# A change to a kernel

A Trainium2 kernel in raw Bass. Each change is traced through the code before it is run; then its result is given, and at the end why.

## The inputs

From the reference program:

~~~python
D_MODEL = 1024
BATCH = 1
SEQ = 256
DEPTH = 2
GRID_W = 64
NA_HEADS = 8
NA_HEAD_DIM = 64
NA_WIDTH = NA_HEADS * NA_HEAD_DIM
NA_WIN_R = 8
NA_WIN_C = 16
DA_HEADS = 4
DA_HEAD_DIM = 64
DA_V_DIM = 2 * DA_HEAD_DIM
DA_WIDTH = DA_HEADS * DA_V_DIM
MIX_WIDTH = NA_WIDTH + DA_WIDTH
IN_COLS = 4 * NA_WIDTH + 4 * DA_WIDTH
Q_BLOCK = 128
T5_BUCKETS = 32
T5_MAX_EXACT = 8
T5_MAX_DIST = 128
NORM_EPS = 1e-6
SUBLN_EPS = 1e-5
N_A_LAYERS = DEPTH // 2
N_B_LAYERS = DEPTH - N_A_LAYERS
POOL_WINDOWS = (2, 4, 8, 16)
N_POOL_GROUPS = len(POOL_WINDOWS)
POOL_GROUP = D_MODEL // N_POOL_GROUPS
HEAD_DIM = 128
N_HEADS = D_MODEL // HEAD_DIM
MOBA_BLOCK = 256
MOBA_TOPK = 3
Q_CHUNK = 64
D_FF = ((8 * D_MODEL // 3 + 255) // 256) * 256
ROPE_THETA = 10000.0
EPS = 1e-6
N_SUBLAYERS = 3
N_MOD = 3 * N_SUBLAYERS
MACARON_WEIGHT = 0.5
_drawn_inputs = setup_inputs
def setup_inputs(seed=0):
    out = dict(first_inputs(seed))
    for name, value in second_inputs(seed + 1).items():
        if name != "x":
            out[name + "_2"] = value
    return out
def setup_inputs(seed=0):
    import zlib
    import numpy as np
    out = dict(_drawn_inputs(seed))
    spreads = {}
    factors = {'norm_g': 5.13,
     'na_rpb': 4.675,
     'subln_g': 8.0,
     'final_g': 4.998,
     'kv_norm_2': 5.571,
     'k_norm_2': 8.0,
     'q_norm_2': 8.0}
    for name, (base, spread) in spreads.items():
        noise = np.random.default_rng([zlib.crc32(name.encode()), seed]).standard_normal(out[name].shape)
        drawn = base * np.exp(spread * noise) if base else spread * noise
        out[name] = __import__('jax').numpy.asarray(drawn.astype(out[name].dtype))
    for name, factor in factors.items():
        out[name] = (out[name] * factor).astype(out[name].dtype)
    return out
~~~

## The kernel

This version passes the check below. Parts that the changes do not touch are left out, as marked.

~~~python
import math
from contextlib import ExitStack
import numpy as np
import concourse.bass as bass
from concourse import mybir
ALU = mybir.AluOpType
ACT = mybir.ActivationFunctionType
AX = mybir.AxisListType
F32 = mybir.dt.float32
F32R = mybir.dt.float32r
P = 128
D = 1024
T = 256
NT = T // P
KC = D // P
# ... lines 16 to 22 left out
NH, DH = 8, 128
# ... lines 24 to 29 left out
N_VEC = 20
QUIET = (("pool", ("up", 0, 1)), ("kv", ("up", 1, 0)))
ADA_RING = 4
ACT_T = {8: 0, 10: 1, **{4 * g + 2: g - 1 for g in range(3, NG)}}
K_MEAN, K_T = {7: 0, 12: 1}, {19: 0, 20: 1}
SUM_STEPS = (5, 7, 9, 11, 12, 14, 15, 18, 22, 29)
POOL_IN = (0, 5, 7, 9, 10, 11, 12, 13, 14, 15)
POOL_UP = (0, *range(5, 2 * NG, 2))
# ... lines 38 to 44 stand in the diff
ADA_BANK = 7
W_IN_ORDER = (2048, 2560, 3072, 0, 512, 1024, 3584, 1536)
IN_GROUPS = (("q", "b"), ("k", "b"), ("v", "b"), ("q", "a"), ("k", "a"), ("v", "a"), ("g", "b"), ("g", "a"))
class Signals:
    def __init__(self, ctx, nc, known):
        self.ctx, self.nc, self.known = ctx, nc, known
        self.sems, self.count, self.seen = {}, {}, {}
    def sem(self, kind):
        if kind not in self.sems:
            self.sems[kind] = self.ctx.enter_context(self.nc.semaphore(kind))
        return self.sems[kind]
    def inc(self, kind, *key):
        self.count[kind] = self.count.get(kind, 0) + 1
        assert (kind, key) not in self.seen, (kind, key)
        self.seen[kind, key] = self.count[kind]
        return self.sem(kind), 1
    def same(self, kind, key, other, other_key):
        self.seen[kind, key] = (other, self.seen[other, other_key])
    def at(self, kind, *key):
        assert not self.known or (kind, key) in self.known, (kind, key)
        value = self.known.get((kind, key), 1)
        if isinstance(value, tuple):
            kind, value = value
        return self.sem(kind), value
# ... lines 69 to 76 left out
    units, first = [], {}
    def column_groups(name, w, groups):
        first[name] = len(units)
# ... lines 80 to 84 left out
        first[name] = len(units)
# ... lines 86 to 89 left out
        column_groups(("up", layer, i), ffn_in[layer, i],
                      [((g * GC, (g + 1) * GC), (DFF + g * GC, DFF + (g + 1) * GC)) for g in range(NG)])
# ... lines 92 to 99 left out
    column_groups("kv", w_kv, [((c, c + 512),) for c in range(0, 2 * D, 512)])
# ... lines 101 to 118 left out
def program(nc, known, x_in, w_in, w_out, ffn_in, ffn_out, pool_w, w_kv, w_q, w_o, ada_w, kv_ada_w,
            norm_cols, ada_b_cols, c_cols, na_bias, t5_bias, lam_rows, sub_cols, qk_rows,
            pool_cols, rope, causal, window_weights, identity, out):
    units, first = weight_units(w_in, w_out, ffn_in, ffn_out, pool_w, w_kv, w_q, w_o)
# ... lines 123 to 143 left out
    for v, half in HALVES:
# ... lines 145 to 159 left out
    with ExitStack() as ctx:
        S = Signals(ctx, nc, known.get("signals", {}))
        job_bank, acc_bank = Banks(known.get("jobs", {})), Banks(known.get("accs", {}))
# ... lines 163 to 171 left out
        hn = sb("hn", [P, NT, D])
# ... lines 173 to 178 left out
        mods = sb("mods", [P, N_VEC, KC])
# ... lines 180 to 189 left out
        trig_w = sb("trig_w", [P, 2, NT, 4, DH // 2])
# ... lines 191 to 209 left out
        kvT = sb("kvT", [P, NH, T])
# ... lines 211 to 216 left out
        with ExitStack() as four:
            q2T = sb("q2T", [P, NH, T], where=four)
            qk = sb("qk", [P, NT, D], where=four)
            rot = sb("rot", [P, NT, D], where=four)
# ... lines 221 to 223 left out
            cross = sb("cross", [P, 512], where=four)
        ps = ctx.enter_context(nc.psum_tensor("ps", [P, 8, 512], F32))
# ... lines 226 to 239 left out
        def bank(b, n=1):
            return ps[:, b:b + n, :].rearrange("p b c -> p (b c)")
        def st(i, n=1):
            return stat[:, i:i + n]
        NORMS = {"a0": (0, None), "a1": (1, None), "f00": (3, (0, 1)), "pool": (4, (3, 4)),
                 "f01": (5, (6, 7)), "kv": (9, (9, 10)), "f10": (6, (11, 12)), "moba": (7, (14, 15)),
                 "f11": (8, (17, 18))}
        pool_units = set()
        for layer in range(DEPTH):
            pool_units |= {first["in", layer] + k for k in POOL_IN}
            pool_units |= {first["out", layer] + k for k in POOL_OUT}
            for i in range(2):
                pool_units |= {first["up", layer, i] + k for k in (*POOL_UP, *POOL_UP_FIRST.get((layer, i), ()))}
                pool_units |= {first["down", layer, i] + k for k in POOL_DOWN}
# ... lines 254 to 260 stand in the diff
        NA_PAIRS = HEADS_NA // 2
        NA_SCORES, NA_PT, NA_OUT = (21, 23, 25, 27), (24, 26, 28, 30), (25, 27, 29, 31)
        GATE_AT = {"b": group_end(6), "a": group_end(7)}
        YT_AT = {29: 0, 31: 1}
        def short_work(layer, s):
# ... lines 266 to 282 left out
        def mb_heads(c):
            return range(4 * c, 4 * c + 4)
# ... lines 285 to 301 left out
        def _(sp):
            sp.dma_start(x[:, 0, :], x_in[0:P, :]).then_inc(x_in_sem[0], 16)
            for u in range(NU):
# ... lines 305 to 315 left out
                if u == 2:
                    for to, src in consts:
                        sp.dma_start(to, src).then_inc(const_in, 16)
# ... lines 319 to 327 left out
            for t in range(NT):
                sp.wait_ge(*S.at("x_ready", "end", t))
# ... lines 330 to 336 left out
        def _(pool):
            pool.memset(minus_half[:], -0.5).then_inc(*S.inc("minus_half_ready"))
            pool.wait_ge(*S.at("minus_half_ready"))
            def rsqrt(at, n, *key):
                pool.wait_ge(*S.at("mean_ready", *key))
                pool.tensor_tensor(st(at, n), st(at, n), minus_half[:, 0:n], ALU.pow).then_inc(
                    *S.inc("rsqrt_ready", *key))
            def low(u):
                if u in pool_units and not (("w_lo_pool", (u,)) in S.seen):
                    pool.wait_ge(*S.at("w_hi_ready", u))
                    for c in range(0, UNIT, LOW_PIECE):
                        piece = slice(c, c + LOW_PIECE)
                        ins = pool.tensor_tensor(w_lo[:, u % RAW, piece], raw[:, u % RAW, piece],
                                                 w_hi[:, u % RING, piece].bitcast(F32), ALU.subtract)
                    ins.then_inc(*S.inc("w_lo_pool", u))
                    S.same("w_lo_ready", (u,), "w_lo_pool", (u,))
            def low_first(u):
                if u in shared_units:
                    pool.wait_ge(*S.at("w_hi_ready", u))
                    for c in range(0, UNIT // 2, LOW_PIECE):
                        piece = slice(c, c + LOW_PIECE)
                        ins = pool.tensor_tensor(w_lo[:, u % RAW, piece], raw[:, u % RAW, piece],
                                                 w_hi[:, u % RING, piece].bitcast(F32), ALU.subtract)
                    ins.then_inc(*S.inc("w_lo_first", u))
            def link(ins):
                n = S.count.get("pool_chain", 0)
                ins.then_inc(*S.inc("pool_chain", n))
                pool.wait_ge(S.sem("pool_chain"), n + 1)
            def rope_keys(g):
                pool.wait_ge(*S.at("kv_copied", g))
                pool.wait_ge(*S.at("trig_ready"))
                for t in range(NT):
                    src = qk[:, t, g * 512:(g + 1) * 512].rearrange("p (h d) -> p h d", d=DH)
                    dst = rot[:, t, g * 512:(g + 1) * 512].rearrange("p (h d) -> p h d", d=DH)
                    half = DH // 2
                    cw1, sw2, cw2, sw1 = (trig_w[:, 1, t, i, :].unsqueeze(1).broadcast_to([P, 4, half])
                                          for i in range(4))
                    x1, x2, o1, o2 = src[:, :, 0:half], src[:, :, half:DH], dst[:, :, 0:half], dst[:, :, half:DH]
                    if t or g:
                        pool.wait_ge(*S.at("roped", "k", g if t else 0, 0 if t else 1))
                    c1, c2 = cross[:, 0:256], cross[:, 256:512]
                    c1, c2 = (c.rearrange("p (h d) -> p h d", h=4) for c in (c1, c2))
# ... lines 379 to 386 left out
                    pool.tensor_tensor(dst, dst, st(48 + 8 * g + 4 * t, 4).unsqueeze(2).broadcast_to([P, 4, DH]),
                                       ALU.mult).then_inc(*S.inc("roped", "k", g, t))
# ... lines 389 to 416 left out
            low(first["pool"])
            low(first["up", 0, 1])
            rsqrt(1, 1, "pool", 1)
            rsqrt(0, 1, "f01", 0)
            low(first["up", 0, 1] + 1)
            low(first["up", 0, 1] + 2)
            rsqrt(1, 1, "f01", 1)
            low_parts(("up", 0, 1))
            low_parts(("down", 0, 1))
            norm("kv", first["kv"] - 1)
            for s in range(16):
                if column_fill(s):
                    low_parts("kv", column_fill(s))
                if s in K_MEAN:
                    rsqrt(48 + 8 * K_MEAN[s], 2 * 4, "k", K_MEAN[s])
                    rope_keys(K_MEAN[s])
            low_parts(("up", 1, 0))
            low_parts(("down", 1, 0))
# ... lines 435 to 450 stand in the diff
        @block.scalar
        def _(act):
            done = [0]
            def fill(upto):
                while done[0] <= min(upto, NU - 1):
                    u = done[0]
                    act.wait_ge(raw_in[u % RAW], raw_value(u))
                    if u >= RING:
                        act.wait_ge(*S.at("unit_used", u - RING))
                    act.activation(w_hi[:, u % RING, :], raw[:, u % RAW, :], ACT.Copy).then_inc(
                        *S.inc("w_hi_ready", u))
                    done[0] += 1
            def norm_stat(name, t, squares=hn):
                act.wait_ge(*S.at("x_ready", name, t))
                act.activation(squares[:, t, :], x[:, t, :], ACT.Square, accum_out=st(t)).then_inc(
                    *S.inc("squares_ready", name, t))
            def norm_scale(name, t, into=hn):
                act.wait_ge(*S.at("rsqrt_ready", name, t))
                act.wait_ge(*S.at("squares_ready", name, t))
                act.activation(into[:, t, :], x[:, t, :], ACT.Copy, scale=st(t)).then_inc(
                    *S.inc("x_hat_ready", name, t))
            def high_part(name, t, half, kind="xT_done"):
# ... lines 473 to 475 left out
                act.activation(hi[:, :, t * P:(t + 1) * P], bank(b).rearrange("p (k c) -> p k c", k=4),
                               ACT.Copy).then_inc(*S.inc("h_hi_ready", name, t, half))
# ... lines 478 to 496 left out
            def norm(name, last, front=norm_front):
# ... lines 498 to 505 left out
                if shift is not None:
                    act.wait_ge(*S.at("mod_ready", NORMS[name][1][1]))
# ... lines 508 to 514 left out
            def copy_pT(into, b, width, *key):
                act.wait_ge(*S.at("pT_done", *key))
                act.activation(into, bank(b)[:, 0:width], ACT.Copy).then_inc(*S.inc("pT_ready", *key))
            def row_copy(name, into=row):
                for half in range(2):
                    b = job_bank["row", name, half]
                    act.wait_ge(*S.at("row_done", name, half))
                    act.activation(into[:, half * 512:half * 512 + 512], bank(b), ACT.Copy).then_inc(
                        *S.inc("row_ready", name, half))
            def exps(s, w, rs, *key):
                for t in range(NT):
                    ins = act.activation(pr1[:, w, t, :], lg1[:, s, t, :], ACT.Exp, bias=st(rs + 2 + t), scale=-1.0,
                                         accum_out=st(rs + t))
# ... lines 528 to 534 left out
            for into, src in first_consts:
                act.dma_start(into, src).then_inc(first_in, 16)
            act.wait_ge(*S.at("minus_half_ready"))
            act.activation(row[:, 0:1], minus_half[:, 0:1], ACT.Exp).then_inc(*S.inc("tables_loaded"))
            def encoder_work(layer, s):
                for what, i in short_work(layer, s):
# ... lines 541 to 562 left out
                    elif what == "na_scores":
                        for h in (2 * i, 2 * i + 1):
                            act.wait_ge(*S.at("row_max_ready", "na", layer, h))
                            load_bias(heads_one.index((layer, "na", h)) + BIASES)
                            exps(h % 2, h % 4, na_stat(h), "na", layer, h)
                    elif what == "da_scores":
                        for m in range(2):
                            act.wait_ge(*S.at("row_max_ready", "da", layer, i, m))
# ... lines 571 to 573 left out
            for layer in range(DEPTH):
# ... lines 575 to 583 left out
                for s in range(32):
                    for g in range(8):
                        if s == group_end(g):
                            what, kind = IN_GROUPS[g]
                            act.wait_ge(*S.at("acc_done", "in", layer, g, 1))
                            b = acc_bank["in", layer, g]
                            both = ps[:, b:b + 2, :]
                            if what in "qk":
                                if g:
                                    act.wait_ge(*S.at("qkT_done", layer, {1: 0, 3: 1, 4: 3}[g], 1))
                                act.activation(qk_stage, both, ACT.Copy).then_inc(*S.inc("qk_staged", layer, g))
                            elif what == "v":
                                act.activation(vv[kind][:], both, ACT.Copy).then_inc(*S.inc("v_ready", layer, kind))
# ... lines 597 to 610 left out
            def final_front(name, t):
                def stat():
                    final_stat(name, t)
                def scaled():
# ... lines 615 to 617 left out
                    act.activation(hn[:, t, :], hn[:, t, :], ACT.Copy, scale=st(2 + t)).then_inc(
# ... lines 619 to 622 left out
            def final_stat(name, t):
                act.wait_ge(*S.at("x_ready", "fin", t))
                if t:
                    act.wait_ge(*S.at("squares_ready", "f00", 0))
                act.activation(squares_of_x, x[:, t, :], ACT.Square, accum_out=st(t)).then_inc(
                    *S.inc("squares_ready", "fin", t))
                act.wait_ge(*S.at("xg_ready", t))
                act.activation(squares_of_xg, hn[:, t, :], ACT.Square, accum_out=st(2 + t)).then_inc(
                    *S.inc("squares_ready", name, t))
            def copy_kT(s):
                if s in K_T:
                    g = K_T[s]
                    for pair in range(2):
# ... lines 636 to 638 left out
                        act.activation(kvT[:, h0:h0 + 2, :].rearrange("p h c -> p (h c)"), bank(b), ACT.Copy).then_inc(
                            *S.inc("kT_ready", g, pair))
            def ffn(layer, i):
                name = ("up", layer, i)
                u0 = first[name]
                def high_act(g):
                    act.wait_ge(*S.at("actT_done", name, g))
                    b = job_bank["actT", name, g]
                    act.activation(a_hi[:, 2 * g:2 * g + 2, :].rearrange("p k c -> p (k c)"), bank(b),
                                   ACT.Copy).then_inc(*S.inc("a_hi_ready", name, g))
                for s in range(4 * NG):
                    for g in range(NG):
                        if s == group_end(g):
                            act.wait_ge(*S.at("acc_done", name, g, 1))
# ... lines 653 to 672 left out
            def pooled_high_half(t, half):
                b = job_bank["mix", t, half]
                act.wait_ge(*S.at("mix_done", t, half))
                act.activation(h_hi[:, 4 * half:4 * half + 4, t * P:(t + 1) * P],
                               bank(b).rearrange("p (k c) -> p k c", k=4), ACT.Copy).then_inc(
# ... lines 678 to 694 left out
            act.wait_ge(*S.at("mod_ready", NORMS["f01"][1][1]))
# ... lines 696 to 704 left out
            for s in range(16):
# ... lines 706 to 709 left out
                for g in [g for g in range(4) if group_end(g) == s]:
                    act.wait_ge(*S.at("acc_done", "kv", g, 1))
                    b = acc_bank["kv", g]
                    into = (qk if g < 2 else kvv)[:, :, (g % 2) * 512:(g % 2) * 512 + 512]
                    act.activation(into, ps[:, b:b + 2, :], ACT.Copy).then_inc(*S.inc("kv_copied", g))
                    if g < 2:
                        act.wait_ge(*S.at("kv_copied", g))
                        for t in range(NT):
                            for h in range(4):
                                hh = slice(g * 512 + h * P, g * 512 + (h + 1) * P)
                                ins = act.activation(rot[:, t, hh], qk[:, t, hh], ACT.Square,
                                                     accum_out=st(48 + 8 * g + 4 * t + h))
                        ins.then_inc(*S.inc("head_squares", "k", g))
                copy_kT(s)
                if s == 13:
                    act.wait_ge(*S.at("mod_ready", 12))
                if s in (13, 15):
                    t = (s - 13) // 2
                    high_halves("f10", t, scale, shift)
            fill(u0 + 11)
# ... lines 730 to 753 stand in the diff
                    ins = act.activation(part, part, ACT.Exp, bias=st(rs + 4 + k), scale=-1.0, accum_out=st(rs + k))
                    if t and k in (1, 3) or k == 3:
                        ins.then_inc(*S.inc("exp_ready", "mb", t, c, k // 2))
            def copy_mb_pT(t, c):
                for j in range(t + 1):
# ... lines 759 to 765 stand in the diff
            norm_stat("moba", 1)
# ... lines 767 to 801 stand in the diff
        @block.vector
        def _(dve):
            done, low_done = [0], [0]
            def link(ins):
                n = S.count.get("dve_chain", 0)
                ins.then_inc(*S.inc("dve_chain", n))
                dve.wait_ge(S.sem("dve_chain"), n + 1)
            def reduce_vector(v, half):
                dve.wait_ge(*S.at("ada_sumT_done", v, half))
                b = job_bank["ada", v, half]
                dve.tensor_reduce(mods[:, v, 4 * half:4 * half + 4], bank(b).rearrange("p (k c) -> p k c", k=4),
                                  AX.X, ALU.add).then_inc(*S.inc("ada_reduced", v, half))
# ... lines 814 to 816 left out
                m = mods[:, v, :]
                link(dve.tensor_tensor(m, m, bcols[:, v, :], ALU.add))
# ... lines 819 to 833 left out
                ins.then_inc(*S.inc("mod_ready", v))
                dve.wait_ge(*S.at("mod_ready", v))
            def ada(j):
# ... lines 837 to 839 left out
                for i in range(2):
                    k = 2 * pair + i
                    src, c = ada_raw[:, j % ADA_RING, i, :], ccol[:, 2, k:k + 1]
# ... lines 843 to 855 left out
            def lows(upto):
                while low_done[0] <= min(upto, NU - 1):
# ... lines 858 to 860 left out
                    elif u not in pool_units:
                        dve.wait_ge(*S.at("w_hi_ready", u))
                        dve.tensor_tensor(w_lo[:, u % RAW, :], raw[:, u % RAW, :], w_hi[:, u % RING, :].bitcast(F32),
                                          ALU.subtract).then_inc(*S.inc("w_lo_dve", u))
                        S.same("w_lo_ready", (u,), "w_lo_dve", (u,))
                    low_done[0] += 1
            def low_second(u):
                if u in shared_units:
                    dve.wait_ge(*S.at("w_hi_ready", u))
                    piece = slice(UNIT // 2, UNIT)
                    dve.tensor_tensor(w_lo[:, u % RAW, piece], raw[:, u % RAW, piece],
                                      w_hi[:, u % RING, piece].bitcast(F32), ALU.subtract).then_inc(
                        *S.inc("w_lo_dve", u))
                    S.same("w_lo_ready", (u,), "w_lo_dve", (u,))
            def fill(upto):
                while done[0] <= min(upto, NU - 1):
                    u = done[0]
                    for v, half in HALVES:
                        if sum_unit.get((v, half), NU) + 4 == u:
                            reduce_vector(v, half)
                    lows(u)
                    for j in ada_at(u):
                        ada(j)
                    done[0] += 1
            def norm_mean(name, t):
                dve.wait_ge(*S.at("squares_ready", name, t))
                dve.tensor_scalar(st(t), st(t), 1.0 / D, EPS, ALU.mult, ALU.add).then_inc(
# ... lines 888 to 900 left out
            def low_part(name, t, half, kind="xT_done"):
# ... lines 902 to 905 left out
                dve.tensor_tensor(lo[:, :, tok], bank(b).rearrange("p (k c) -> p k c", k=4),
                                  hi[:, :, tok].bitcast(F32), ALU.subtract).then_inc(
# ... lines 908 to 925 left out
            def add_update(src, name, gate, gate_row=row):
                def update(t):
                    dve.wait_ge(*S.at("acc_done", src, t))
# ... lines 929 to 933 left out
                    dve.tensor_tensor(x[:, t, :], bank(b, 2), x[:, t, :], ALU.add).then_inc(
                        *S.inc("x_ready", name, t))
                return update
            def loaded(t):
                dve.wait_ge(x_in_sem[t], 16)
                dve.tensor_scalar(st(61), st(61), 1.0, None, ALU.mult).then_inc(*S.inc("x_ready", "a0", t))
                dve.wait_ge(*S.at("x_ready", "a0", t))
            def bias_wait(i):
                dve.wait_ge(bias_in[i % BIASES], 16 * (i // BIASES + 1))
            def logits(s, rs, i, *key):
                b = job_bank[("scores", *key)]
                dve.wait_ge(*S.at("scores_done", *key))
# ... lines 946 to 949 left out
                ins.then_inc(*S.inc("row_max_ready", *key))
# ... lines 951 to 998 left out
            def encoder_work(layer, s):
                for what, h in short_work(layer, s):
# ... lines 1001 to 1029 left out
                    elif what == "diff":
# ... lines 1031 to 1041 left out
                        dve.reciprocal(st(52 + NT * h, NT), st(r0, NT)).then_inc(*S.inc("diff_ready", layer, h))
                    elif what == "na_out":
# ... lines 1044 to 1049 left out
                        dve.tensor_tensor(pair, bank(b)[:, 0:NT * P].rearrange("p (t j d) -> p t j d", t=NT, j=2),
                                          r.unsqueeze(3).broadcast_to([P, NT, 2, DH_NA]), ALU.mult).then_inc(
                            *S.inc("y_ready", "na", layer, h))
                    elif what == "sub_mean":
                        dve.wait_ge(*S.at("sub_squares", layer, HEADS_DA - 1))
                        dve.tensor_scalar(st(44, NT * HEADS_DA), st(44, NT * HEADS_DA), 1.0 / DV_DA, SUB_EPS,
                                          ALU.mult, ALU.add).then_inc(*S.inc("mean_ready", "sub", layer))
# ... lines 1057 to 1060 left out
            for layer in range(DEPTH):
# ... lines 1062 to 1065 left out
                for s in range(32):
                    for kind in "ba":
                        if s == GATE_AT[kind]:
# ... lines 1069 to 1071 left out
                            dve.scalar_tensor_tensor(out=ga[:], in0=ga[:], scalar=1.0, in1=ps[:, b:b + 2, :],
                                                     op0=ALU.add, op1=ALU.mult).then_inc(
# ... lines 1074 to 1086 left out
            def final_update(t):
# ... lines 1088 to 1090 left out
                dve.wait_ge(*S.at("x_ready", "fin", t))
                dve.tensor_tensor(hn[:, t, :], x[:, t, :], row[:], ALU.mult).then_inc(*S.inc("xg_ready", t))
# ... lines 1093 to 1096 left out
                dve.tensor_scalar(st(2 + t), st(2 + t), 1.0 / D, EPS, ALU.mult, ALU.add).then_inc(
                    *S.inc("mean_ready", "f00", t))
                dve.tensor_scalar(x[:, t, :], hn[:, t, :], st(t), None, ALU.mult).then_inc(*S.inc("x_ready", "f00", t))
                dve.wait_ge(*S.at("x_ready", "f00", t))
                dve.wait_ge(*S.at("rsqrt_ready", "f00", t))
                dve.tensor_scalar(st(2 + t), st(2 + t), st(t), None, ALU.mult).then_inc(
                    *S.inc("final_scale_ready", t))
            def ffn(layer, i):
                name = ("up", layer, i)
                u0 = first[name]
                def low_act(g):
# ... lines 1108 to 1110 left out
                    dve.tensor_tensor(a_lo[sl].rearrange("p k c -> p (k c)"), bank(b),
                                      a_hi[sl].rearrange("p k c -> p (k c)").bitcast(F32),
                                      ALU.subtract).then_inc(*S.inc("a_lo_ready", name, g))
# ... lines 1114 to 1140 left out
            def gate01(t):
                dve.wait_ge(*S.at("acc_done", ("pool",), t))
# ... lines 1143 to 1146 left out
            def add01(t):
                dve.wait_ge(*S.at("gated01", t))
                dve.tensor_tensor(x[:, t, :], bank(acc_bank[("pool",), t], 2), x[:, t, :], ALU.add).then_inc(
                    *S.inc("x_ready", "f01", t))
            def modulate_half(t, half):
# ... lines 1152 to 1158 left out
                dve.tensor_tensor(hn[:, t, c], hn[:, t, c], pool_rows[:, 1, c], ALU.add).then_inc(
# ... lines 1160 to 1163 left out
            def pooled_low(t):
                for half in range(2):
# ... lines 1166 to 1168 left out
                    dve.tensor_tensor(h_lo[:, ch, tok], bank(b).rearrange("p (k c) -> p k c", k=4),
                                      h_hi[:, ch, tok].bitcast(F32), ALU.subtract).then_inc(
# ... lines 1171 to 1189 left out
            norm_mean("f01", 1)
            lows(u + 4)
            stage_first("f01", 1, scale, shift)
            low_part("f01", 1, 0)
            low_part("f01", 1, 1)
# ... lines 1195 to 1215 stand in the diff
                    *S.inc("mean_ready", *key))
            u0 = first["kv"]
            norm("kv", u0 - 1, add_update(("down", 0, 1), "kv", ("down", 0, 1)))
            scale10, shift10 = norm_cols_of("f10")
            for s in range(16):
# ... lines 1221 to 1225 left out
                if column_fill(s):
                    fill(u0 + column_fill(s))
                if s in K_MEAN:
                    head_mean(48 + 8 * K_MEAN[s], 8, "k", K_MEAN[s])
                if s == 14:
                    fill(u0 + 10)
            fill(u0 + 11)
            ffn(1, 0)
            q, o = first["q"], first["o"]
            update = add_update(("down", 1, 0), "moba", ("down", 1, 0))
            scale, shift = norm_cols_of("moba")
            assert vec_end[15] <= q - 1
            def q_factor(t, c):
# ... lines 1239 to 1249 stand in the diff
                    b = job_bank["scores", "mb", t, c, k // 2 if t else 0]
                    at = (k % 2 if t else k) * n
                    ins = dve.tensor_tensor_reduce(mb_part(pr2, t, c, k), bank(b)[:, at:at + n],
                                                   mask[:, t * P:t * P + n], q_scale[:, t, h:h + 1], 3.0e38,
                                                   ALU.add, ALU.min, st(rs + 4 + k))
                    if k == 3 or t and k == 1:
                        ins.then_inc(*S.inc("row_max_ready", "mb", t, c, k // 2))
                if t == 0:
                    S.same("row_max_ready", ("mb", t, c, 0), "row_max_ready", ("mb", t, c, 1))
            def mb_out(t, c):
                rs = mb_stat(t, c)
                dve.wait_ge(*S.at("exp_ready", "mb", t, c, 1))
                link(dve.reciprocal(st(rs, 4), st(rs, 4)))
                dve.wait_ge(*S.at("out_done", "mb", t, c))
                b = job_bank["out", "mb", t, c]
                dve.tensor_tensor(hn[:, t, c * 512:c * 512 + 512].rearrange("p (h d) -> p h d", h=4),
                                  bank(b).rearrange("p (h d) -> p h d", h=4),
                                  st(rs, 4).unsqueeze(2).broadcast_to([P, 4, DH]), ALU.mult).then_inc(
                    *S.inc("y_ready", "mb", t, c))
            update(0)
            norm_mean("moba", 0)
            stage_first("moba", 0, scale, shift)
            low_part("moba", 0, 0)
            low_part("moba", 0, 1)
# ... lines 1274 to 1304 stand in the diff
            mb_out(1, 1)
            low_part("o", 1, 1, "yT_done")
            norm("f11", first["up", 1, 1] - 1, add_update(("o",), "f11", "o"))
            ffn(1, 1)
            update = add_update(("down", 1, 1), "end", ("down", 1, 1))
# ... lines 1310 to 1312 left out
        def _(pe):
            uses, last_job = [], {b: None for b in JOB_BANKS}
            def job(kind, key, freed):
                b = next(iter(last_job))
                before = last_job.pop(b)
                if before:
                    pe.wait_ge(*S.at(*before))
                last_job[b] = freed
                job_bank[(kind, *key)] = b
                return b
            def acc_use(key, freed):
                n = len(uses)
                if n >= 2:
                    pe.wait_ge(*S.at(*uses[n - 2]))
                uses.append(freed)
                acc_bank[key] = 2 * (n % 2)
                return 2 * (n % 2)
            def half_step(u, t, nk, k_in_lhs, lhs, banks, start, stop, done=None):
# ... lines 1331 to 1349 left out
                if done:
                    ins.then_inc(*S.inc("acc_done", *done))
# ... lines 1352 to 1368 left out
            def column_product(name, groups, ready, freed, after):
                u0, b = first[name if name in first else name[0]], {}
                for s, (g, t, i) in enumerate(column_steps(groups)):
                    if g not in b:
                        b[g] = acc_use((*name, g), freed(g))
                    if g == 0:
                        lhs_wait(ready(t, (i,)))
                    half_step(u0 + 2 * g + i, t, 4, 4 * i, (h_hi, h_lo), [b[g] + t], i == 0, i == 1,
                              done=(*(name if name[0] != "up" else (name,)), g, t) if i == 1 else None)
                    if t == 1:
                        ada_jobs(u0 + 2 * g + i)
                    after(s)
# ... lines 1381 to 1402 left out
            def h_ready(name):
                return lambda t, halves: [(k, name, t, half) for half in halves for k in ("h_hi_ready", "h_lo_ready")]
            def transpose_half(name, t, half, event, waits=()):
                lhs_wait(waits)
                b = job(event, (name, t, half), ("h_lo_ready", name, t, half))
                src = x_hat01 if name == "f01" else hn
# ... lines 1409 to 1427 left out
            def make_row(name, col, waits=()):
                lhs_wait(waits)
                for half in range(2):
                    b = job("row", (name, half), ("row_ready", name, half))
                    for k in range(4):
                        kk = 4 * half + k
                        ins = pe.transpose(bank(b)[:, k * P:(k + 1) * P], col[:, kk:kk + 1].broadcast_to([P, P]),
                                           ident[:])
                    ins.then_inc(*S.inc("row_done", name, half))
            def encoder_work(layer, s):
                for what, h in short_work(layer, s):
# ... lines 1439 to 1450 left out
                    elif what in ("na_scores", "da_scores"):
# ... lines 1452 to 1456 left out
                        for t in range(NT):
                            for j in range(2):
# ... lines 1459 to 1462 left out
                                if t == NT - 1:
                                    ins.then_inc(*S.inc("scores_done", *keys[j]))
# ... lines 1465 to 1505 left out
            for layer in range(DEPTH):
# ... lines 1507 to 1521 left out
                for s, (i, t) in enumerate(((0, 0), (1, 0), (0, 1), (2, 0), (3, 0), (1, 1), (2, 1), (3, 1))):
# ... lines 1523 to 1525 left out
                    lhs_wait(h_ready(("y", layer))(t, (half,)))
# ... lines 1527 to 1531 left out
            def keys_T(s):
                if s in K_T:
                    g = K_T[s]
                    for t in range(NT):
                        pe.wait_ge(*S.at("roped", "k", g, t))
# ... lines 1537 to 1580 left out
            def pool_product(t, b, groups):
# ... lines 1582 to 1590 left out
                if groups[-1] == 3:
                    ins.then_inc(*S.inc("acc_done", ("pool",), t))
# ... lines 1593 to 1598 left out
            S.same("unit_used", (u,), "acc_done", (("pool",), NT - 1))
            ada_jobs(u)
            ffn(0, 1, "f01", 8, "kv")
            def after_kv(s):
                if s == 2:
                    norm_T("kv", 1)
                keys_T(s)
                if s in (13, 15):
                    norm_T("f10", (s - 13) // 2, "kv")
            column_product(("kv",), 4, h_ready("kv"), lambda g: ("kv_copied", g), after_kv)
            ffn(1, 0, "f10", 13, "moba")
            def queries_T(t, c):
                pe.wait_ge(*S.at("roped", "q", t, c))
                b = job("q2T", (t, c), ("q2T_ready", t, c))
# ... lines 1613 to 1629 stand in the diff
                    b = job("pT", ("mb", t, c, j), ("pT_ready", "mb", t, c, j))
                    for i in range(4):
                        at = j * 512 + i * P
                        ins = pe.transpose(bank(b)[:, i * P:(i + 1) * P], pr2[:, c, at:at + P], ident[:])
                    ins.then_inc(*S.inc("pT_done", "mb", t, c, j))
            def mb_out(t, c):
                pe.wait_ge(*S.at("kv_copied", 3))
                b = job("out", ("mb", t, c), ("y_ready", "mb", t, c))
                for k, h in enumerate(mb_heads(c)):
                    if k in (0, 2 * t):
                        pe.wait_ge(*S.at("pT_ready", "mb", t, c, k // 2))
                    for block_ in range(t + 1):
                        at = (k * (t + 1) + block_) * P
                        ins = pe.matmul(bank(b)[:, k * P:(k + 1) * P], pT2[:, c, at:at + P],
                                        kvv[:, block_, h * P:(h + 1) * P], start=(block_ == 0), stop=(block_ == t))
                ins.then_inc(*S.inc("out_done", "mb", t, c))
            def mb_yT(t, c):
                transpose_half("o", t, c, "yT_done", [("y_ready", "mb", t, c)])
# ... lines 1648 to 1686 stand in the diff
            o_half(1, 1)
            o_half(2, 1)
            del last_job[ADA_BANK]
            norm_T("f11", 0)
            o_half(3, 1)
            ffn(1, 1, "f11", 19, "end")
        return {"signals": S.seen, "jobs": job_bank.given, "accs": acc_bank.given}
# ... lines 1694 to 1766 left out
~~~

## The check

Each version is built for the chip and then run in the instruction-level simulator with its race detector on. The run must end, and the outputs must be finite and agree with the reference within bounds. A version can fail by a data race, a semaphore race, a deadlock, NaN or inf, wrong values, a read of memory that it has not written, or a refusal by the build. The simulator fills memory that was never written with NaN and refuses most reads of bytes that still belong to an earlier tile.

## Change 1, to the kernel above

~~~diff
--- before.py
+++ after.py
@@ -38,7 +38,7 @@
 POOL_UP_FIRST = {(0, 0): (1, 2), (0, 1): (1, 2)}
 POOL_KV = (0, 3)
 POOL_OUT = (0, 1)
-POOL_Q = (0, 2, 3)
+POOL_Q = (0,)
 POOL_O = (0, 1, 2)
 POOL_DOWN = (1, 3, 5, 7)
 JOB_BANKS = (4, 5, 6)
@@ -254,7 +254,7 @@
         pool_units -= {first["up", 1, 0]}
         pool_units |= {first["kv"] + k for k in POOL_KV} | {first["q"] + k for k in POOL_Q} | {first["pool"]}
         pool_units |= {first["o"] + k for k in POOL_O}
-        shared_units = {first["in", 1] + 1, first["kv"] + 1, first["up", 1, 1] + 1}
+        shared_units = {first["in", 1] + 1, first["kv"] + 1, first["up", 1, 1] + 1, first["q"] + 1, first["q"] + 3}
         assert not pool_units & shared_units
         Q_K_T = {6: 0, 8: 1, 17: 3, 20: 4}
         DA_SCORES, DA_DIFF, DA_PT, DA_OUT = (10, 13, 16, 19), (12, 15, 18, 21), (14, 17, 20, 23), (15, 18, 21, 24)
@@ -435,16 +435,16 @@
             q, o = first["q"], first["o"]
             rsqrt(0, 1, "moba", 0)
             low(q)
-            low(q + 2)
+            low_first(q + 1)
             rsqrt(1, 1, "moba", 1)
-            low(q + 3)
+            low_first(q + 3)
             rsqrt(48, 4, "q", 0, 0)
+            low(o)
             rsqrt(52, 4, "q", 0, 1)
-            low(o)
             rsqrt(56, 4, "q", 1, 0)
             low(o + 1)
+            low(o + 2)
             rsqrt(60, 4, "q", 1, 1)
-            low(o + 2)
             norm("f11", first["up", 1, 1] - 1)
             low_parts(("up", 1, 1))
             low_parts(("down", 1, 1))
@@ -730,24 +730,18 @@
             ffn(1, 0)
             q, o = first["q"], first["o"]
             scale, shift = norm_cols_of("moba")
-            def q_copy(t, c):
+            def q_square(t, c):
                 act.wait_ge(*S.at("acc_done", "q", c, t))
-                act.activation(qk[:, t, c * 512:c * 512 + 512], bank(acc_bank["q", c] + t), ACT.Copy).then_inc(
-                    *S.inc("q_copied", c, t))
-            def q_squares(t, c):
-                act.wait_ge(*S.at("q_copied", c, t))
-                for k, h in enumerate(mb_heads(c)):
-                    ins = act.activation(hn[:, t, h * P:(h + 1) * P], qk[:, t, h * P:(h + 1) * P], ACT.Square,
-                                         accum_out=st(48 + 8 * t + 4 * c + k))
-                ins.then_inc(*S.inc("head_squares", "q", t, c))
+                act.activation(hn[:, t, c * 512:c * 512 + 512], bank(acc_bank["q", c] + t), ACT.Square).then_inc(
+                    *S.inc("q_squared", t, c))
             def copy_q2T(t, c):
                 b = job_bank["q2T", t, c]
                 act.wait_ge(*S.at("q2T_done", t, c))
                 act.activation(q2T[:, 4 * c:4 * c + 4, t * P:(t + 1) * P], bank(b).rearrange("p (h c) -> p h c", h=4),
                                ACT.Copy).then_inc(*S.inc("q2T_ready", t, c))
-            def mb_exps(t, c):
+            def mb_exps(t, c, heads=range(4)):
                 rs = mb_stat(t, c)
-                for k in range(4):
+                for k in heads:
                     if t == 0 and k == 0 or t and k in (0, 2):
                         act.wait_ge(*S.at("row_max_ready", "mb", t, c, k // 2))
                     part = mb_part(pr2, t, c, k)
@@ -759,7 +753,7 @@
                     copy_pT(pT2[:, c, j * 512:j * 512 + 512], job_bank["pT", "mb", t, c, j], 512, "mb", t, c, j)
             norm_stat("moba", 0)
             norm_scale("moba", 0)
-            fill(q)
+            fill(q + 1)
             act.wait_ge(*S.at("mod_ready", NORMS["moba"][1][1]))
             high_halves("moba", 0, scale, shift)
             fill(q + 2)
@@ -767,35 +761,33 @@
             act.dma_start(mask[:], causal).then_inc(mask_in, 16)
             fill(q + 3)
             norm_scale("moba", 1)
-            q_copy(0, 0)
-            q_squares(0, 0)
+            q_square(0, 0)
             high_halves("moba", 1, scale, shift)
-            q_copy(0, 1)
+            q_square(0, 1)
             copy_q2T(0, 0)
-            q_squares(0, 1)
             fill(o)
+            q_square(1, 0)
+            fill(o + 1)
             mb_exps(0, 0)
-            q_copy(1, 0)
             copy_q2T(0, 1)
-            q_squares(1, 0)
+            fill(o + 2)
             copy_mb_pT(0, 0)
-            fill(o + 1)
-            mb_exps(0, 1)
-            q_copy(1, 1)
             copy_q2T(1, 0)
+            q_square(1, 1)
+            mb_exps(0, 1, (0, 1))
             high_part("o", 0, 0, "yT_done")
+            mb_exps(0, 1, (2, 3))
+            fill(o + 3)
+            mb_exps(1, 0, (0, 1))
             copy_mb_pT(0, 1)
-            fill(o + 2)
-            mb_exps(1, 0)
-            q_squares(1, 1)
+            mb_exps(1, 0, (2, 3))
             copy_q2T(1, 1)
+            copy_mb_pT(1, 0)
             high_part("o", 0, 1, "yT_done")
-            fill(o + 3)
-            copy_mb_pT(1, 0)
             mb_exps(1, 1)
-            row_copy("o")
             copy_mb_pT(1, 1)
             high_part("o", 1, 0, "yT_done")
+            row_copy("o")
             high_part("o", 1, 1, "yT_done")
             norm("f11", first["up", 1, 1] - 1)
             ffn(1, 1)
@@ -1195,21 +1187,38 @@
             rotary_factors()
             fill(u + 3)
             ffn(0, 1)
+            def rope_views(t, c):
+                src = bank(acc_bank["q", c] + t).rearrange("p (h d) -> p h d", d=DH)
+                dst = rot[:, t, c * 512:c * 512 + 512].rearrange("p (h d) -> p h d", d=DH)
+                half = DH // 2
+                factors = [trig_w[:, 0, t, i, :].unsqueeze(1).broadcast_to([P, 4, half]) for i in range(4)]
+                crosses = [cross[:, i * 256:i * 256 + 256].rearrange("p (h d) -> p h d", h=4) for i in range(2)]
+                return src[:, :, 0:half], src[:, :, half:DH], dst[:, :, 0:half], dst[:, :, half:DH], factors, crosses
+            def rope_cross(t, c, i):
+                x1, x2, o1, o2, (cw1, sw2, cw2, sw1), crosses = rope_views(t, c)
+                dve.wait_ge(*S.at("acc_done", "q", c, t))
+                dve.tensor_tensor(crosses[i], x2 if i else x1, sw2 if i else sw1, ALU.mult).then_inc(
+                    *S.inc("crossed", t, c, i))
+            def rope_rest(t, c):
+                x1, x2, o1, o2, (cw1, sw2, cw2, sw1), (c1, c2) = rope_views(t, c)
+                dve.wait_ge(*S.at("q_squared", t, c))
+                for i in range(2):
+                    dve.wait_ge(*S.at("crossed", t, c, i))
+                dve.tensor_tensor(x1, x1, cw1, ALU.mult)
+                link(dve.tensor_tensor(x2, x2, cw2, ALU.mult))
+                dve.tensor_tensor(o1, x1, c2, ALU.subtract)
+                dve.tensor_tensor(o2, x2, c1, ALU.add).then_inc(*S.inc("roped", "q", t, c))
+                dve.wait_ge(*S.at("roped", "q", t, c))
             def rope_queries(t, c):
-                dve.wait_ge(*S.at("q_copied", c, t))
-                cols_ = slice(c * 512, c * 512 + 512)
-                src, dst = (a[:, t, cols_].rearrange("p (h d) -> p h d", d=DH) for a in (qk, rot))
-                half = DH // 2
-                cw1, sw2, cw2, sw1 = (trig_w[:, 0, t, i, :].unsqueeze(1).broadcast_to([P, 4, half]) for i in range(4))
-                x1, x2, o1, o2 = src[:, :, 0:half], src[:, :, half:DH], dst[:, :, 0:half], dst[:, :, half:DH]
-                c1, c2 = (cross[:, i * 256:i * 256 + 256].rearrange("p (h d) -> p h d", h=4) for i in range(2))
-                dve.tensor_tensor(o1, x1, cw1, ALU.mult)
-                dve.tensor_tensor(o2, x2, cw2, ALU.mult)
-                dve.tensor_tensor(c1, x1, sw1, ALU.mult)
-                link(dve.tensor_tensor(c2, x2, sw2, ALU.mult))
-                dve.tensor_tensor(o2, o2, c1, ALU.add)
-                dve.tensor_tensor(o1, o1, c2, ALU.subtract).then_inc(*S.inc("roped", "q", t, c))
-                dve.wait_ge(*S.at("roped", "q", t, c))
+                rope_cross(t, c, 0)
+                rope_cross(t, c, 1)
+                rope_rest(t, c)
+            def query_mean(t, c):
+                at = 48 + 8 * t + 4 * c
+                dve.wait_ge(*S.at("q_squared", t, c))
+                dve.tensor_reduce(st(at, 4), hn[:, t, c * 512:c * 512 + 512].rearrange("p (h d) -> p h d", d=DH),
+                                  AX.X, ALU.add).then_inc(*S.inc("head_squares", "q", t, c))
+                head_mean(at, 4, "q", t, c)
             def head_mean(at, n, *key):
                 dve.wait_ge(*S.at("head_squares", *key))
                 dve.tensor_scalar(st(at, n), st(at, n), 1.0 / DH, EPS, ALU.mult, ALU.add).then_inc(
@@ -1239,11 +1248,12 @@
                 at = 48 + 8 * t + 4 * c
                 dve.wait_ge(*S.at("rsqrt_ready", "q", t, c))
                 link(dve.tensor_scalar(q_scale[:, t, 4 * c:4 * c + 4], st(at, 4), -DH ** -0.5, None, ALU.mult))
-            def mb_logits(t, c):
+            def mb_logits(t, c, heads=range(4)):
                 rs = mb_stat(t, c)
                 if t:
                     dve.wait_ge(*S.at("pT_done", "mb", 0, c, 0))
-                for k, h in enumerate(mb_heads(c)):
+                for k in heads:
+                    h = 4 * c + k
                     if k % (4 - 2 * t) == 0:
                         dve.wait_ge(*S.at("scores_done", "mb", t, c, k // 2 if t else 0))
                     n = P * (t + 1)
@@ -1274,31 +1284,34 @@
             update(1)
             fill(q + 1)
             norm_mean("moba", 1)
-            rope_queries(0, 0)
-            head_mean(48, 4, "q", 0, 0)
+            fill(q + 3)
             stage_first("moba", 1, scale, shift)
+            rope_cross(0, 0, 0)
             low_part("moba", 1, 0)
+            rope_cross(0, 0, 1)
             low_part("moba", 1, 1)
-            fill(q + 3)
+            rope_rest(0, 0)
+            query_mean(0, 0)
+            rope_queries(0, 1)
             q_factor(0, 0)
-            rope_queries(0, 1)
-            head_mean(52, 4, "q", 0, 1)
             dve.wait_ge(mask_in, 16)
             mb_logits(0, 0)
+            query_mean(0, 1)
+            rope_queries(1, 0)
+            query_mean(1, 0)
             q_factor(0, 1)
-            rope_queries(1, 0)
-            head_mean(56, 4, "q", 1, 0)
             mb_logits(0, 1)
+            mb_out(0, 0)
             q_factor(1, 0)
-            mb_out(0, 0)
+            mb_logits(1, 0, (0, 1))
             low_part("o", 0, 0, "yT_done")
+            mb_logits(1, 0, (2, 3))
             rope_queries(1, 1)
+            query_mean(1, 1)
+            fill(o + 3)
             mb_out(0, 1)
-            mb_logits(1, 0)
-            head_mean(60, 4, "q", 1, 1)
             low_part("o", 0, 1, "yT_done")
             q_factor(1, 1)
-            fill(o + 3)
             mb_logits(1, 1)
             mb_out(1, 0)
             low_part("o", 1, 0, "yT_done")
@@ -1613,17 +1626,16 @@
                 for k, h in enumerate(mb_heads(c)):
                     ins = pe.transpose(bank(b)[:, k * P:(k + 1) * P], rot[:, t, h * P:(h + 1) * P], ident[:])
                 ins.then_inc(*S.inc("q2T_done", t, c))
-            def mb_scores(t, c):
+            def mb_scores(t, c, j=0):
                 pe.wait_ge(*S.at("q2T_ready", t, c))
                 pe.wait_ge(*S.at("kT_ready", c, 1))
                 n, each = P * (t + 1), 4 - 2 * t
-                for j in range(t + 1):
-                    b = job("scores", ("mb", t, c, j), ("row_max_ready", "mb", t, c, j if t else 1))
-                    for k in range(each):
-                        h = 4 * c + each * j + k
-                        ins = pe.matmul(bank(b)[:, k * n:(k + 1) * n], q2T[:, h, t * P:(t + 1) * P], kvT[:, h, 0:n],
-                                        start=True, stop=True)
-                    ins.then_inc(*S.inc("scores_done", "mb", t, c, j))
+                b = job("scores", ("mb", t, c, j), ("row_max_ready", "mb", t, c, j if t else 1))
+                for k in range(each):
+                    h = 4 * c + each * j + k
+                    ins = pe.matmul(bank(b)[:, k * n:(k + 1) * n], q2T[:, h, t * P:(t + 1) * P], kvT[:, h, 0:n],
+                                    start=True, stop=True)
+                ins.then_inc(*S.inc("scores_done", "mb", t, c, j))
             def mb_pT(t, c):
                 for j in range(t + 1):
                     pe.wait_ge(*S.at("exp_ready", "mb", t, c, j if t else 1))
@@ -1648,39 +1660,42 @@
             def after_q(s):
                 if s == 2:
                     norm_T("moba", 1)
-                if s == 3:
+                if s == 4:
                     queries_T(0, 0)
-                if s == 4:
+                if s == 5:
                     mb_scores(0, 0)
-                if s == 5:
+                if s == 6:
                     queries_T(0, 1)
-                if s == 6:
-                    mb_scores(0, 1)
-                    mb_pT(0, 0)
             last_job[ADA_BANK] = ("ada_used", N_ADA - 2 * HALF_SLOTS - 1)
-            column_product(("q",), 2, h_ready("moba"), lambda g: ("q_copied", g, 1), after_q)
-            b_o = [acc_use((("o",), t), ("x_ready", "f11", t)) for t in range(NT)]
+            column_product(("q",), 2, h_ready("moba"), lambda g: ("roped", "q", 1, g), after_q)
+            b_o = {}
             def o_half(i, t):
+                if t not in b_o:
+                    b_o[t] = acc_use((("o",), t), ("x_ready", "f11", t))
                 lhs_wait(h_ready("o")(t, (i // 2,)))
                 row_pair_half(("o",), 4, i, t, (h_hi, h_lo), b_o)
+            mb_scores(0, 1)
+            mb_pT(0, 0)
+            queries_T(1, 0)
             mb_out(0, 0)
-            queries_T(1, 0)
+            mb_scores(1, 0, 0)
+            mb_yT(0, 0)
+            mb_scores(1, 0, 1)
+            o_half(0, 0)
             mb_pT(0, 1)
-            mb_yT(0, 0)
-            mb_scores(1, 0)
+            o_half(1, 0)
             mb_out(0, 1)
-            o_half(0, 0)
             queries_T(1, 1)
+            mb_pT(1, 0)
             mb_yT(0, 1)
-            o_half(1, 0)
-            mb_scores(1, 1)
-            mb_pT(1, 0)
+            mb_scores(1, 1, 0)
+            mb_scores(1, 1, 1)
             o_half(2, 0)
             mb_out(1, 0)
-            make_row("o", mods[:, 16, :], [("mod_ready", 16)])
             mb_pT(1, 1)
             o_half(3, 0)
             mb_yT(1, 0)
+            make_row("o", mods[:, 16, :], [("mod_ready", 16)])
             mb_out(1, 1)
             o_half(0, 1)
             mb_yT(1, 1)
~~~

### Trace

**Step 1. Hunks in order.**
- Constants: `POOL_Q` becomes `(0,)`. `shared_units` gains `q+1` and `q+3`. This touches `w_lo`, `raw`, `w_hi` and the `w_lo_*` semaphores.
- Pool: `low_first(q + 1)` and `low_first(q + 3)` replace `low(q + 2)` and `low(q + 3)`. `low(o)` and `low(o + 2)` each move ahead of one rsqrt.
- ACT: `q_square` squares a PSUM accumulator bank into `hn`. `q_copied` is gone, `q_squared` is new, `mb_exps` takes `heads`, and the call order changes.
- DVE: rope works from PSUM (`rope_cross`, `rope_rest`), `query_mean` reduces `hn`, `mb_logits` takes `heads`, and the call order changes.
- PE: `mb_scores` takes `j`, accumulators are freed by `roped`, `b_o` is a lazy dict, and the job order changes.

**Step 2. Low halves.** Do all four q units get a `w_lo`?
- Unit q: Pool `low`.
- Units q+1 and q+3: Pool writes columns 0 to UNIT/2 through `low_first`, and `low_second` covers `slice(UNIT // 2, UNIT)`.
- Unit q+2: it is no longer in `pool_units`, so `elif u not in pool_units` gives it to DVE.

The `low_second` call (lines 858-860) and PE's wait on `w_lo_first` are left out. They serve the shared units already present, and the set is the only selector visible. `assert not pool_units & shared_units` holds, since q+1 and q+3 left `POOL_Q`.

**Step 3. Rope arithmetic.** `crosses[0]` = x1·sw1 and `crosses[1]` = x2·sw2. The in-place products are x1·cw1 and x2·cw2. Then o1 = x1·cw1 − c2 and o2 = x2·cw2 + c1, which equals the removed form. Could o1 read a stale x1? The `link` waits for the second product on a strict FIFO engine, the first product precedes it, and o1 comes after that wait. c1 and c2 are covered by the waits on `crossed`. The next `rope_cross` overwrites `cross` only after `dve.wait_ge(*S.at("roped", "q", t, c))`.

**Step 4. Operand rules.** Each new DVE instruction has at most one PSUM tensor input: x1 or x2 beside `trig_w` or `cross`. The PSUM writes are F32, as the Trainium skill's PSUM page requires. The outputs o1, o2 and `cross` are in SBUF. `q_square` reads one bank of 512 columns.

**Step 5. ACT and DVE on one PSUM bank.** `q_square(t, c)` waits on `acc_done q c t`, and `rope_cross(t, c, i)` waits on the same event. Both read `bank(acc_bank["q", c] + t)`. What orders them? For (0,0), ACT may read the bank while DVE forms `crosses[0]`, and no line separates them. The writes do not overlap the square, because `rope_rest` first waits on `q_squared`. So no value depends on the order and no conflicting pair includes a write. The skill's PSUM page does say that two engines reading one bank and quadrant at once collide on silicon. Whether the simulator's detector counts a read against a read is not shown by any printed line. This stays open as the main risk.

**Step 6. Accumulator reuse.** Group g is freed by `("roped", "q", 1, g)`, that is t=1, c=g. DVE ropes (0,0),(0,1),(1,0),(1,1), so `roped q 1 0` follows both banks of group 0, and each rope follows its square. `o` t=0 takes group 0's banks at `o_half(0, 0)` and t=1 takes group 1's at `o_half(0, 1)`. `acc_use` waits on `uses[n - 2]`, the right event in both cases. `b_o[t]` is filled before `row_pair_half`, whose body is left out.

**Step 7. `hn`, `cross`, `rot` and statistics.** `q_square(1, 0)` overwrites `hn[:, 1]`, which held the moba input. `norm_T("moba", 1)` is issued at s == 2, ahead of any t=1 product, and PE matmuls and transposes complete in order, so `acc_done` covers it. `query_mean` reads `hn` before DVE's `mb_out` rewrites it, and `head_mean` waits for the reduction. Pool's earlier use of `cross`, `rot` and st(48..63) ends at `roped k`, which PE's `keys_T` awaited before the q product.

**Step 8. Semaphores fed by two engines.** `head_squares` now gets 1 and 2 from ACT (keys) and 3 to 6 from DVE. DVE waited for 2 in `head_mean` for key group 1, so its own increments cannot fill that wait. `roped` stays Pool 1 to 4, DVE 5 to 8. `crossed` is DVE only, `q_squared` ACT only. The order of `mean_ready` for q, (0,0),(0,1),(1,0),(1,1), matches Pool's rsqrt order.

**Step 9. Start of the product.** Can DVE's earlier `fill(q + 3)` block `stage_first("moba", 1)`? It needs `w_hi_ready` q+3. ACT fills q+3 before `norm_scale("moba", 1)`, as before, so that fill does not need moba 1. `ada_at` is left out, but bank 7 is lent to jobs here. At s=4 PE waits for `roped q 0 0`, at s=5 for `q2T_ready 0 0`, which follows only `q_square(0, 1)`, and at s=6 for `roped q 0 1`. None needs `fill(o)`, so the product ends and units q to q+3 become used.

**Step 10. Job rotation over four banks.** The order is q2T00, s00, q2T01, s01, pT00, q2T10, out00, s10/0, yT00, s10/1, pT01, out01, q2T11, pT10/0, pT10/1, yT01, s11/0, s11/1, out10, pT11/0, pT11/1, yT10, row0, row1, out11, yT11. From pT00 on, each waits for the job four back.
- First: q2T10 needs `row_max` of s00. DVE gives it before `rope_queries(1, 0)`.
- Middle: s10/0 needs `row_max` 01, given before `mb_out(0, 0)`. q2T11 needs `h_lo` of yT00, issued after logits of heads 0 and 1, whose scores precede yT00 on PE.
- pT10/0 needs `row_max` 1 0 1 and the matching exps. ACT runs these before `copy_q2T(1, 1)`.
- s11/0 needs `q2T_ready 1 1`, and s11/1 needs `pT_ready 1 0 0`. ACT issues both before `high_part("o", 0, 1)`.
- Last: row1 needs `pT_ready 1 1 0`. ACT copies it before `row_copy`. yT11 needs `h_lo` of yT10, which DVE runs before `mb_out(1, 1)`.

No cycle appears. `q_factor(1, 1)` waits for Pool behind `low(o + 2)`, whose `w_hi` ACT made before `copy_mb_pT(0, 0)`.

**Step 11. `pr2` and `pT2`.** Split logits for t=1 keep `dve.wait_ge(*S.at("pT_done", "mb", 0, c, 0))` in both calls. `mb_exps(0, 1, (2, 3))` omits the row-max wait, but the (0, 1) call on the same queue met the single event for t=0. `copy_mb_pT(1, 0)` waits for a `pT_done` that PE issues after `mb_out(0, 0)` has read `pT2[:, 0]`.

**Step 12. Weighing.** Every dependence followed is closed. The riskiest new access is DVE's in-place PSUM product, closed by `dve.wait_ge(*S.at("q_squared", t, c))`. The unordered read pair of step 5 is the only candidate fault, and it would show as a bank conflict. The forecast is a pass, with that reservation.

Verdict before the run: it passes the check (chance of passing: 76 in 100).

### Result

The version failed with a data race.

~~~text
PsumBankConflict: PSUM bank conflict (core 0): DVE READ(ps) and the earlier Activation READ(ps) both use PSUM bank 2, partitions 0-31, and nothing orders them: the earlier instruction is Activation instruction #550 and engine DVE is only synchronized with Activation instructions through #549.
Prior Instruction I-2575 : ACT Activation wait:S[acc_done]>=119 out=[dt.float32@hn_set:[[2048, 128], [1, 512]]] in=[dt.float32@ps_set+1024:[[4096, 128], [1, 512]], 0, 1, 0] func=ActivationFunctionType.Square  update:S[q_squared]++1
Current Instruction I-4880 : DVE TensorTensor wait:S[acc_done]>=119 out=[dt.float32@cross_set:[[512, 128], [1, 256]]] in=[dt.float32@ps_set+1024:[[4096, 128], [128, 4], [1, 64]], dt.float32@trig_w_set+192:[[1024, 128], [0, 4], [1, 64]]] op=AluOpType.mult  update:S[crossed]++1
~~~

## Trying a fix

Step 5 found it. `q_square(0, 0)` (I-2575, writing `hn` from offset 0) and `rope_cross(0, 0, 0)` (I-4880, `trig_w` offset 192, so `sw1`) both wait only for `acc_done` 119 and read bank 2. Every `rope_cross` call needs `q_squared` first, so the wait belongs inside it.

~~~diff
--- before.py
+++ after.py
@@ -1198,4 +1198,5 @@
                 x1, x2, o1, o2, (cw1, sw2, cw2, sw1), crosses = rope_views(t, c)
                 dve.wait_ge(*S.at("acc_done", "q", c, t))
+                dve.wait_ge(*S.at("q_squared", t, c))
                 dve.tensor_tensor(crosses[i], x2 if i else x1, sw2 if i else sw1, ALU.mult).then_inc(
                     *S.inc("crossed", t, c, i))
~~~

All four (t, c) pairs now have the ACT read finished before any DVE access to their bank. No count or space changes. A cycle is the new risk: `q_square(0, 0)` stands before `high_halves("moba", 1)` on ACT and needs no later DVE work, while the other crosses are followed at once by `rope_rest`, which already waited. A second race hidden behind the first, in the reordered jobs or left-out helpers, remains possible. Chance of passing: 84 in 100.

The patched version passed the check.

The run confirms that the added wait closes the refused pair; the patched version was not run on a chip. The patch cures the fault: each square now completes before DVE first reads its bank. It gives up the overlap of square and crosses. The wait on `q_squared` in `rope_rest` is now implied by `crossed`. The wait could also stand at the call sites, before `rope_cross(0, 0, 0)` and in `rope_queries`.

## Why change 1 failed

The deciding rule is on the Trainium skill's PSUM page, and the check enforces it: no two engines may touch one bank and quadrant at once, reads against reads included. Neither read changes what the other should see, yet the pair is refused. In the original kernel only ACT's `q_copy` read the bank, and DVE roped `qk` in SBUF after `q_copied`.

On a chip the outputs could be wrong if the reads overlap: the same page reports status 1004 and wrong data for a ScalarE read beside a VectorE read.

The trace in hindsight. Step 5 found the exact pair, rightly said "no line separates them" and named the rule for silicon, but left open whether the check enforces it. Its conclusion "So no value depends on the order" is false for a chip: the PSUM page it cites includes reads against reads, reports the error on 20 of 20 executes, and says that colliding readers mostly get wrong data. The two waits, both `S.at("acc_done", "q", c, t)`, were enough to decide it.

Step 12 then says "Every dependence followed is closed", which contradicts step 5. It ranks the in-place product as the riskiest new access. The wait on `q_squared` does close that product, but the unordered access reported was a cross before it. Step 2 has a slip that does not bear on the failure: it says that q+1 left `POOL_Q`, but `(0, 2, 3)` never held 1; only q+2 and q+3 left. Step 4 checked operand legality per instruction and could not see a conflict between engines. The four-back job pairs in step 10 hold on recount, and the patched version passes with that order.

To carry over. When a change brings a second engine to a PSUM bank, check that one engine's completion orders the other's first access to that bank and quadrant, even if both only read. A shared wait on the matmul orders neither against the other.
